# A change to a kernel

A Trainium2 kernel in Tile. Each change is traced through the code before it is run; then its result is given, and at the end why.

## The inputs

From the reference program:

~~~python
D_MODEL = 1024
BATCH = 1
SEQ = 256
DEPTH = 2
GRID_W = 64
CTX_LEN = 256
EPS = 1e-6
ROPE_BASE = 10000.0
ATTN_BLOCK = 128
A_HEADS = 4
A_DK = 128
A_DV = 128
A_WIDTH = A_HEADS * A_DK
HGRN_CHUNK = 16
B_HEADS = 4
B_HALF = 64
B_DV = 2 * B_HALF
B_WIDTH = B_HEADS * B_DV
EVEN_IN = 5 * A_WIDTH + 3 * B_WIDTH
C_HEADS = 16
C_KV_HEADS = 4
C_HEAD_DIM = 64
C_WINDOW = 128
ODD_IN = (C_HEADS + 2 * C_KV_HEADS) * C_HEAD_DIM
N_EXPERTS = 16
N_GROUPS = 4
EXPERTS_PER_GROUP = N_EXPERTS // N_GROUPS
TOP_K = 2
D_EXPERT = 1024
MOE_BLOCK = 128
N_EVEN = (DEPTH + 1) // 2
N_ODD = DEPTH // 2
F32 = jnp.float32
HEAD_DIM = 64
ATT_HEADS = D_MODEL // HEAD_DIM
ATT_WIDTH = ATT_HEADS * HEAD_DIM
ROT_DIM = HEAD_DIM // 4
ROPE_THETA = 500000.0
DILATED_PATTERNS = ((128, 1), (512, 4), (2048, 16))
MAX_REACH = 2048
Q_BLOCK = 128
SSM_WIDTH = D_MODEL // 2
SSM_GROUP = 16
SSM_GROUPS = SSM_WIDTH // SSM_GROUP
SSM_STATE = 64
POOL_WIDTH = 2 * D_MODEL
POOL_WINDOWS = (2, 4, 8, 16)
RMS_EPS = 1e-6
def setup_inputs(seed=0):
    out = dict(first_inputs(seed))
    for name, value in second_inputs(seed + 1).items():
        if name != "x":
            out[name + "_2"] = value
    return out
def setup_inputs(seed=0):
    import zlib
    import numpy as np
    out = dict(_drawn_inputs(seed))
    spreads = {}
    factors = {'hgrn_lb_logits': 8.0,
     'hgrn_onorm_g': 3.212,
     'swa_sink': 8.0,
     'ssm_a_re_2': 200.0,
     'ssm_glu_b_2': 8.0,
     'ssm_a_im_2': 33.768,
     'ssm_log_dt_2': 39.192,
     'ssm_b_re_2': 46.664,
     'ssm_b_im_2': 46.32,
     'ssm_c_re_2': 47.344,
     'ssm_c_im_2': 46.896}
    for name, (base, spread) in spreads.items():
        noise = np.random.default_rng([zlib.crc32(name.encode()), seed]).standard_normal(out[name].shape)
        drawn = base * np.exp(spread * noise) if base else spread * noise
        out[name] = __import__('jax').numpy.asarray(drawn.astype(out[name].dtype))
    for name, factor in factors.items():
        out[name] = (out[name] * factor).astype(out[name].dtype)
    return out
~~~

## The kernel

This version passes the check below. Parts that the changes do not touch are left out, as marked.

~~~python
import itertools
import math
from contextlib import ExitStack
import numpy as np
import concourse.bass as bass
import concourse.tile as tile
from concourse import mybir
from concourse._compat import with_exitstack
from concourse.bass import ds
F32 = mybir.dt.float32
F32R = mybir.dt.float32r
BF16 = mybir.dt.bfloat16
# ... lines 13 to 15 left out
OP = mybir.AluOpType
AX = mybir.AxisListType
P = 128
D = 1024
# ... lines 20 to 37 left out
    same = (i[:, None] // CH) == (i[None, :] // CH)
# ... lines 39 to 77 left out
class Kern:
    NW = 14
    NS = 3
    def __init__(self, ctx, tc, a, out, dbg=None):
# ... lines 82 to 84 left out
        self.R = ctx.enter_context(tc.tile_pool(name="R", bufs=1))
        self.W = ctx.enter_context(tc.tile_pool(name="W", bufs=self.NW))
        self.hl = ctx.enter_context(tc.tile_pool(name="hl", bufs=3))
# ... lines 88 to 92 left out
        on = C.tile([P, P], BF16, name="ones_b")
# ... lines 94 to 107 left out
    def consts(self):
# ... lines 109 to 111 left out
        tmp = self.R.tile([P, D], F32, name="ctmp", tag="big", bufs=5)
        at = 0
# ... lines 114 to 127 left out
    def unit(self, name, dt=F32):
        t = self.W.tile([P, 2048], dt, name=name, tag="w")
        if dt == F32:
            o = LAY["half"][0]
            with self.nc.allow_non_contiguous_dma("small"):
                self.nc.sync.dma_start(t[:, :1], self.a["const"][:, o:o + 1])
        else:
            self.nc.gpsimd.tensor_copy(t[:, :1], self.ident[:, :1])
        return t
# ... lines 137 to 149 left out
    def split(self, v, perm=False):
        nc = self.nc
        k, c = v.shape[1], v.shape[2]
        h = self.hl.tile([P, 1024], F32R, name="wh", tag="wh")[:, :k * c].rearrange("p (k c) -> p k c", k=k)
        l = self.hl.tile([P, 1024], F32R, name="wl", tag="wl")[:, :k * c].rearrange("p (k c) -> p k c", k=k)
# ... lines 155 to 166 left out
    def rows(self, W, K, c0, cn=512, perm=False):
# ... lines 168 to 183 left out
    def feat(self, outs, W, K, c0, x, xs, cn=512, perm=False, chk=False, it=None):
        for k, h, l in it or self.rows(W, K, c0, cn, perm):
            xh, xl = x(k)
            for i, o in enumerate(outs):
                cs = slice(i * P, (i + 1) * P)
                self.mm3(o, h[:, cs], l[:, cs], xh[:, xs], xl[:, xs], k == 0 and not (chk and i % 2), k == K - 1, chk)
    def tokm(self, outs, W, K, c0, x, ts, cn=512, chk=False):
# ... lines 191 to 195 left out
    def rsqrt(self, v, shape):
        nc, wk = self.nc, self.wk
# ... lines 198 to 202 left out
        for _ in range(3):
# ... lines 204 to 211 left out
        nc, wk = self.nc, self.wk
# ... lines 213 to 222 left out
    def rstd_of(self, ss, m, n=D, fac=None):
# ... lines 224 to 226 left out
        if fac is not None:
            for _ in range(2):
                nc.vector.tensor_tensor(v, v, fac, op=OP.mult)
        nc.vector.tensor_scalar(v, v, 1.0 / n, EPS, op0=OP.mult, op1=OP.add)
        return self.rsqrt(v, [P, m])
    def squares(self, t, c, big):
        nc, wk = self.nc, self.wk
        cs = slice(c * 512, (c + 1) * 512)
        j = wk.tile([P, 512], F32, name="sq", tag="yg", bufs=self.ygb)
        self.last_sq = nc.scalar.activation(j, self.X[t][:, cs], AF.Square, accum_out=self.nss[:, t, c:c + 1]).ins
        if not big:
            j = wk.tile([P, 512], F32, name="sqg", tag="yg", bufs=self.ygb)
            nc.vector.tensor_tensor(j, self.X[t][:, cs], self.gains[:, 0, cs], op=OP.mult)
            self.last_sq = nc.scalar.activation(j, j, AF.Square, accum_out=self.nss[:, 2 + t, c:c + 1]).ins
    def behind_norm(self):
        st = ExitStack()
        for i in (self.last_sq, self.last_dg):
            if i is not None:
# ... lines 245 to 260 left out
    def ada_setup(self):
        nc, wk, a = self.nc, self.wk, self.a
# ... lines 263 to 272 left out
        self.md = [self.tc.dram_tile([2, 4, D], F32, name="md%d" % l) for l in range(2)]
# ... lines 274 to 289 left out
        nc, wk, ps = self.nc, self.wk, self.ps
        M = self.C.tile([P, 512], F32, name="M", tag="M", bufs=1)
        ab, gf = self.ada_bias(layer, i, M)
        W = self.a["ada_w"][layer]
# ... lines 294 to 331 left out
    def mod_row(self, layer, r, v, tag, bufs=2, pool=None):
        t = (pool or self.wk).tile([P, D], F32, name="mr", tag=tag, bufs=bufs)
        self.nc.gpsimd.dma_start(t, self.md[layer][r, v:v + 1, :].to_broadcast([P, D]))
# ... lines 335 to 337 left out
    def norm_Ts(self, groups, hT, bank, ahead=None, pool=False, rstd=None):
        nc, wk = self.nc, self.wk
# ... lines 340 to 343 left out
        else:
            rstd = self.rstd_rows([x for g in groups for x in g[0]], D, [hT[1][:, 2 * j:2 * j + 2, sl[i]] for i in range(m) for j in range(4)])
# ... lines 346 to 361 left out
        for q, j in todo:
# ... lines 363 to 365 left out
            _, A, B, _ = groups[j][:4]
# ... lines 367 to 378 left out
    def router_prep(self, layer, NT):
        nc, ps, wk = self.nc, self.ps, self.wk
        nr = (NT + 1) // 2
        self.RG, self.rows2 = [], []
        self.SB = self.C.tile([P, 2, NE], F32, name="SB", tag="SB", bufs=1)
        sp = ps.tile([P, 2, NE], F32, name="sbp", tag="tp", bufs=self.tpb)
        for r in range(nr):
            u = self.W.tile([P, 2, D], F32, name="mrow", tag="w")
            for v in range(2):
                nc.sync.dma_start(u[:, v], self.md[layer][r, v + 1:v + 2, :].to_broadcast([P, D]))
            self.rows2.append(u)
# ... lines 390 to 395 left out
            nc.vector.tensor_reduce(s1, t.rearrange("p k e -> p e k"), axis=AX.X, op=OP.add)
# ... lines 397 to 400 left out
        self.NT = NT
    def router_half(self, c, lp, order):
        nc, ps, wk = self.nc, self.ps, self.wk
        cs = slice(c * 512, (c + 1) * 512)
# ... lines 405 to 407 left out
        for r in order:
            xt = wk.tile([P, 4, 256], F32, name="xrT", tag="g4", bufs=self.g4b)
            for i in range(2):
                X = self.X[2 * r + i]
                tp = ps.tile([P, 4, P], F32, name="tp", tag="tp", bufs=self.tpb)
                for k in range(4):
                    nc.tensor.transpose(tp[:, k, :], X[:, c * 512 + k * P:c * 512 + (k + 1) * P], self.ident)
                nc.scalar.copy(xt[:, :, i * P:(i + 1) * P], tp)
                j = wk.tile([P, 512], F32, name="sq", tag="t2", bufs=self.t2b)
                nc.scalar.activation(j, X[:, cs], AF.Square, accum_out=self.rss[:, 2 * r + i, c:c + 1])
            for j in range(4):
                nc.tensor.matmul(lp[32 * j:32 * j + 32, 256 * r:256 * r + 256], self.RG[r][:, c * 4 + j, :], xt[:, j, :],
# ... lines 420 to 430 stand in the diff
        ls = wk.tile([P, 512], F32, name="ls", tag="t2", bufs=self.t2b)
        nc.vector.tensor_copy(ls[:, :n], lp[:, :n])
        lt = ps.tile([P, 4, P], F32, name="lt", tag="tp", bufs=self.tpb)
        for t in range(NT):
# ... lines 435 to 437 left out
        nc.vector.tensor_scalar(v, v, 1.0 / D, EPS, op0=OP.mult, op1=OP.add)
# ... lines 439 to 442 left out
        nc.vector.tensor_reduce(self.lg, lt[:, :NT, :].rearrange("p t (j e) -> p t e j", j=4)[:, :, :NE, :], axis=AX.X, op=OP.add)
# ... lines 444 to 449 left out
    def layer0(self):
        nc, tc, a = self.nc, self.tc, self.a
        with ExitStack() as st:
# ... lines 453 to 456 left out
            hu = [[self.unit("hT%s%d" % (s, i), F32R) for i in range(2)] for s in "hl"]
            xs = []
            for t in range(4):
                x = self.R.tile([P, D], F32, name="xin", tag="big", bufs=5)
# ... lines 461 to 463 left out
            hk = [[v8(u) for u in p] for p in hu]
# ... lines 465 to 482 left out
            def first():
                nonlocal pre
                for n, _ in enumerate(self.ada_group(0, 0)):
                    if n == 6:
                        pre = itertools.chain([next(pre)], pre)
                HU.extend(v8(self.unit("hu%d" % h)) for h in range(4))
                HU.append(v8(self.unit("vh")))
                S.extend(self.unit("S%d" % d).rearrange("p (n c) -> p n c", n=16) for d in range(2))
# ... lines 491 to 497 left out
            def acc2(tag):
                return [ps.tile([P, 512], F32, name="mm", tag=tag, bufs=4 if tag == "up" else 2) for _ in range(2)]
# ... lines 500 to 512 left out
            Y = [self.R.tile([P, D], F32, name="Y", tag="big", bufs=5) for _ in range(4)]
# ... lines 514 to 518 left out
            def ev_g(t, cs, pm):
                s = wk.tile([P, 256], F32, name="sgg", tag="t2", bufs=self.t2b)
                nc.scalar.activation(s, pm, AF.Sigmoid)
                nc.vector.tensor_tensor(g[t][:, cs], pm, s, op=OP.mult)
# ... lines 523 to 528 left out
            tok_seg(1536, lambda t, cs, pm: nc.vector.tensor_copy(v[:, t, cs], pm))
# ... lines 530 to 543 left out
            tok_seg(3584, lambda t, cs, pm: nc.scalar.copy(va[:, t, cs], pm), "um")
# ... lines 545 to 553 left out
            self.X = []
            W2 = a["even_w_out"][0]
            for t in range(4):
                xt = self.R.tile([P, D], F32, name="xin", tag="big", bufs=5)
                src = a["x"][0] if t < 2 else a["ctx"][0]
                nc.scalar.dma_start(xt, src[(t % 2) * P:(t % 2 + 1) * P, :])
                self.X.append(xt)
            lp = None
            for c in range(2):
                cs = slice(c * 512, (c + 1) * 512)
                o = [ps.tile([P, 512], F32, name="mm", tag="mm" if c and t < 2 else "up", bufs=2 if c and t < 2 else 4) for t in range(4)]
                for k, h, l in self.rows(W2, 8, c * 512):
# ... lines 566 to 569 left out
                    if c == 0 and k == 3:
                        more(100)
                        self.hook = None
                        g1u = self.W.tile([P, 2, D], F32, name="g1", tag="w")
                        for r in range(2):
                            nc.sync.dma_start(g1u[:, r], self.md[0][r, 0:1, :].to_broadcast([P, D]))
# ... lines 576 to 580 left out
                for t in range(4):
                    tt = wk.tile([P, 512], F32, name="tt", tag="t2", bufs=self.t2b)
                    nc.vector.tensor_tensor(tt, o[t], g1[t // 2][:, cs], op=OP.mult)
                    (nc.gpsimd if c and t % 2 else nc.vector).tensor_tensor(self.X[t][:, cs], self.X[t][:, cs], tt, op=OP.add)
# ... lines 585 to 589 left out
        nc, wk = self.nc, self.wk
# ... lines 591 to 600 left out
        nc, wk, a = self.nc, self.wk, self.a
# ... lines 602 to 609 left out
    def hgrn(self, HU, v, Y, S2):
        nc, wk, ps, a = self.nc, self.wk, self.ps, self.a
# ... lines 612 to 633 left out
        for h in range(4):
            o_ps = None
            st = []
            for d in range(2):
# ... lines 638 to 686 left out
                for t in order:
                    cs = range(4) if d == 0 else range(3, -1, -1)
                    for c in cs:
# ... lines 690 to 715 left out
        nc, wk = self.nc, self.wk
        on = self.ong
# ... lines 718 to 720 left out
    def head_norm(self, y, gain, scale):
        nc, wk = self.nc, self.wk
        y3 = y.rearrange("p (h v) -> p h v", v=P)
        sq = wk.tile([P, 4, P], F32, name="hsq", tag="t2", bufs=self.t2b)
        nc.scalar.activation(sq, y3, AF.Square)
        ss = wk.tile([P, 4], F32, name="hss", tag="hss", bufs=2)
        nc.vector.tensor_reduce(ss, sq, axis=AX.X, op=OP.add)
# ... lines 728 to 731 left out
    def diff_attn(self, qT, kT, va, Y, more):
        nc, wk, ps, a = self.nc, self.wk, self.ps, self.a
# ... lines 734 to 739 left out
        nc.vector.tensor_reduce(e, pr, axis=AX.X, op=OP.add)
# ... lines 741 to 747 left out
        for t in range(4):
# ... lines 749 to 752 left out
            for h in range(4):
# ... lines 754 to 758 left out
                for m in range(2):
                    nc.vector.tensor_reduce(nm[:, m:m + 1], sp[m][:, :kn], axis=AX.X, op=OP.max)
# ... lines 761 to 779 left out
    def route(self, NT, CB):
# ... lines 781 to 791 left out
        nc.vector.tensor_reduce(gs,pr,axis=AX.X,op=OP.max)
        gm=w.tile([P,NT],F32,name="gm",tag="gm",bufs=1)
        nc.vector.tensor_reduce(gm,gs,axis=AX.X,op=OP.max)
# ... lines 795 to 797 left out
        nc.vector.tensor_reduce(gm,gs,axis=AX.X,op=OP.max)
# ... lines 799 to 807 left out
        for r in range(2):
            nc.vector.tensor_reduce(gm,sm,axis=AX.X,op=OP.max)
# ... lines 810 to 812 left out
            nc.vector.tensor_reduce(gm,o,axis=AX.X,op=OP.max)
# ... lines 814 to 833 left out
        nc.vector.tensor_reduce(mx,pp[:1,NT,:],axis=AX.X,op=OP.max)
# ... lines 835 to 845 left out
        def weights():
            nc.vector.tensor_reduce(wts,tmp,axis=AX.X,op=OP.add)
# ... lines 848 to 859 left out
        def rows_of(es):
# ... lines 861 to 870 left out
            nc.vector.tensor_reduce(tokf[:,es],ip[:,es,0:2],axis=AX.X,op=OP.add)
            nc.vector.tensor_reduce(wrow[:,es],ip[:,es,2:5],axis=AX.X,op=OP.add)
# ... lines 873 to 880 left out
        nc.vector.tensor_reduce(pl,tm2,axis=AX.X,op=OP.add)
        nc.vector.tensor_tensor(tm2,oh,consts['eid'][:,None,None,:].to_broadcast([P,2,NT,NE]),op=OP.mult)
        ex=w.tile([P,2,NT],F32,name="ex",tag="ex",bufs=1)
        nc.vector.tensor_reduce(ex,tm2,axis=AX.X,op=OP.add)
        inn=w.tile([P,2,NT],F32,name="inn",tag="inn",bufs=1)
        nc.vector.tensor_scalar(inn,pl,float(CB),None,op0=OP.is_lt)
        R=dict(idx=idx,wts=wts,cnt=cnt,mxi=mxi,ex=ex,pl=pl,inn=inn,tokf=tokf,wrow=wrow,oh=oh_)
        if CB==128:
# ... lines 889 to 896 left out
            R.update(dest=dest)
        return R
    def ffn(self, layer, NT, CB, rs, after, side=None):
        nc, tc, a = self.nc, self.tc, self.a
        wg, wu, wd = a["moe_w_gate"][layer], a["moe_w_up"][layer], a["moe_w_down"][layer]
        with ExitStack() as st:
            self.ps = ps = st.enter_context(tc.tile_pool(name="psM%d" % layer, bufs=1, space=bass.MemoryType.PSUM, reuse_waits="tile"))
            self.wk = wk = st.enter_context(tc.tile_pool(name="wkM%d" % layer, bufs=1, reuse_waits="tile"))
            big = CB == 128
            self.tpb = 2 if big else 1
            self.t2b = 2
            self.ygb = 4 if big else 2
            h2d = tc.dram_tile([NT * P, D], F32, name="h2d%d" % layer)
            xs = self.X[:NT]
            if big:
                yd = tc.dram_tile([(NE - self.NS) * CB + 1, D], F32, name="yd%d" % layer)
                z = wk.tile([1, D], F32, name="zrow", tag="yg", bufs=self.ygb)
                nc.vector.memset(z, 0.0)
                nc.gpsimd.dma_start(yd[(NE - self.NS) * CB:, :], z)
# ... lines 916 to 931 stand in the diff
                    nc.scalar.copy(b[1], h)
                    self.last_p = e.tensor_tensor(b[2], h, b[1], op=OP.subtract).ins
                    self.hb.append(b)
            tc.keep_in_program_order(nc.scalar.preload_act_table_set("silu_and_others"))
            R = self.route(NT, CB)
            g2u = self.W.tile([P, 2, D], F32, name="g2", tag="w")
            g2 = {}
            for i, r in enumerate(sorted(set(rs))):
                nc.sync.dma_start(g2u[:, i], self.md[layer][r, 3:4, :].to_broadcast([P, D]))
# ... lines 941 to 948 left out
                nc.vector.tensor_tensor(xs[t], xs[t], f, op=OP.add)
            def add_ps(t, c, o, n):
                if big:
                    if n % 2 == 0:
                        self.fs = wk.tile([P, 2, 512], F32, name="fs", tag="s", bufs=1)
                    f = self.fs[:, n % 2]
                else:
                    f = wk.tile([P, 512], F32, name="fs", tag="yg", bufs=self.ygb)
                cs = slice(c * 512, (c + 1) * 512)
                nc.vector.tensor_tensor(f, o, g2[rs[t]][:, cs], op=OP.mult)
                (nc.gpsimd if n % 2 else nc.vector).tensor_tensor(xs[t][:, cs], xs[t][:, cs], f, op=OP.add)
                self.squares(t, c, big)
            if not big:
                nc.gpsimd.tensor_tensor(self.fpg, self.fpg, self.preg[:, 0], op=OP.mult)
            self.nss = self.C.tile([P, 4, 2], F32, name="nss", tag="rss", bufs=1)
            over = lambda: self.overflow(NT, CB, wg, wu, wd, h2d, R, self.K, add1)
            if big:
                self.run_moe(NT, wg, wu, wd, h2d, yd, R, add, add_ps, over, after)
            else:
                self.run_small(NT, wg, wu, wd, R, add_ps, over, after, side)
    def preload(self, layer, n):
        self.pre = [self.wload(self.a["moe_w_gate"][layer][0], 2 * i, 2, 0, D) for i in range(n)]
    def gather(self, CB, h2d, idx, e, slot=0):
        nc, w, ps, ident = self.nc, self.wk, self.ps, self.ident
        if CB == 128:
            u = self.xu[slot % 2]
            xh, xl = u[:, 0], u[:, 1]
            xg = w.tile([P, D], F32, name="xg", tag="xg", bufs=1)
            nc.gpsimd.indirect_dma_start(out=xg[:], out_offset=None, in_=h2d[:, :], in_offset=bass.IndirectOffsetOnAxis(ap=idx[:, e:e + 1], axis=0))
            for q in range(2):
                tp = ps.tile([P, 4, P], F32, name="tp", tag="tp", bufs=self.tpb)
                for c in range(4):
                    nc.tensor.transpose(tp[:, c, :], xg[:, (q * 4 + c) * P:(q * 4 + c + 1) * P], ident)
                self.split_evac(xh[:, q * 4:q * 4 + 4, :], xl[:, q * 4:q * 4 + 4, :], tp)
            return (xh, xl)
        xT = w.tile([P, 8, CB], F32, name="xT", tag="xT", bufs=2)
        xg = w.tile([P, 512], F32, name="xg", tag="yg", bufs=self.ygb)
        nc.gpsimd.indirect_dma_start(out=xg[:], out_offset=None, in_=h2d.rearrange("t (h c) -> (t h) c", h=2), in_offset=bass.IndirectOffsetOnAxis(ap=idx[:, e:e + 1], axis=0))
        tp = ps.tile([P, 4, P], F32, name="tp", tag="tp", bufs=self.tpb)
        for c in range(4):
            nc.tensor.transpose(tp[:, c, :], xg[:, c * P:(c + 1) * P], ident)
        nc.vector.tensor_copy(xT.rearrange("p (h c) s -> p c h s", h=2), tp.rearrange("p c (h s) -> p c h s", h=2))
        return xT
    def mm(self, CB, out, x, load, mid=None):
        nc = self.nc
        for k0 in range(0, 8, 2):
# ... lines 995 to 997 left out
            for k in range(k0, k0 + 2):
                if CB == 128:
                    h, l = self.split(v[:, k - k0:k - k0 + 1])
                    for f in range(2):
                        cs = slice(f * 512, (f + 1) * 512)
                        self.mm3(out[:, f], x[0][:, k], x[1][:, k], h[:, 0, cs], l[:, 0, cs], k == 0, k == 7)
# ... lines 1004 to 1007 left out
    def gate(self, CB, xT, lg, mid=None):
        nc, w, ps = self.nc, self.wk, self.ps
        shp = [P, 2, 512] if CB == 128 else [P, 512]
        G = ps.tile(shp, F32, name="G", tag="G", bufs=1)
        self.mm(CB, G, xT, lg, mid)
        s = w.tile(shp, F32, name="s", tag="s", bufs=1 if CB == 128 else 2)
# ... lines 1014 to 1019 left out
    def up(self, CB, s, xT, lu):
        nc, ps = self.nc, self.ps
        U = ps.tile([P, 2, 512] if CB == 128 else [P, 512], F32, name="U", tag="U", bufs=1)
        self.mm(CB, U, xT, lu)
# ... lines 1024 to 1028 left out
    def gu(self, CB, xT, lg, lu):
        s = self.gate(CB, xT, lg)
        self.up(CB, s, xT, lu)
        return s
    def hidden_T(self, CB, s):
        nc, w, ps, ident = self.nc, self.wk, self.ps, self.ident
        if CB == 128:
            hT = (self.hu[:, 0], self.hu[:, 1])
# ... lines 1037 to 1041 left out
        else:
            hT = w.tile([P, 8, CB], F32, name="hTe", tag="hTe", bufs=2)
# ... lines 1044 to 1048 left out
    def down(self, CB, s, ld, store, wr=None, hT=None):
        nc, w, ps = self.nc, self.wk, self.ps
        hT = hT or self.hidden_T(CB, s)
        shp = [P, 2, 512] if CB == 128 else [P, 512]
        Y = ps.tile(shp, F32, name="Y", tag="Y", bufs=1)
        self.mm(CB, Y, hT, ld)
        if store is None:
            return Y
        y = w.tile(shp, F32, name="y", tag="yg", bufs=self.ygb)
        if wr is not None:
            nc.vector.tensor_scalar(y[:, 0], Y[:, 0], wr, None, op0=OP.mult)
            nc.scalar.mul(y[:, 1], Y[:, 1], wr)
        elif CB == 128:
            nc.vector.tensor_copy(y[:, 0], Y[:, 0])
            nc.scalar.copy(y[:, 1], Y[:, 1])
        else:
            nc.vector.tensor_copy(y, Y)
        store(y)
    def run_moe(self, NT, wg, wu, wd, h2d, yd, R, add, add_ps, over, after):
        nc, tc, w, ps, CB = self.nc, self.tc, self.wk, self.ps, P
        ld = lambda W: (lambda k: self.pre.pop(0) if self.pre else self.wload(W, k, 2, 0, D))
        order = list(range(2, NT)) + [0, 1]
        n0 = NE - self.NS
        ohT, ys = [], []
        def onehot(i):
            for t in range(NT):
                f = w.tile([P, 1], F32, name="tokt", tag="tokt", bufs=2)
                nc.vector.tensor_scalar(f, R["tokf"][:, n0 + i:n0 + i + 1], -float(P * t), None, op0=OP.add)
                nc.vector.tensor_scalar(ohT[0][:, i * NT + t], self.K["iota"], f, None, op0=OP.is_equal)
        def parts(i, c, Y):
            wr = R["wrow"][:, n0 + i:n0 + i + 1]
# ... lines 1080 to 1095 left out
        xT = self.gather(CB, h2d, R["idx"], 0, 0)
        s = self.gate(CB, xT, ld(wg[0]))
        for e in range(NE - 1):
            xn = self.gather(CB, h2d, R["idx"], e + 1, e + 1)
            self.up(CB, s, xT, ld(wu[e]))
            if e == NE // 2:
                self.late = [self.last_l, self.last_h, self.last_m, self.last_dma]
            xT = xn
            hT = []
            old = s
            s = self.gate(CB, xT, ld(wg[e + 1]), lambda: hT.extend(self.hidden_T(CB, old)))
            if e < n0:
                self.down(CB, None, ld(wd[e]), lambda y: nc.gpsimd.dma_start(yd[e * CB:e * CB + CB, :], y.rearrange("p h c -> p (h c)")),
                          R["wrow"][:, e:e + 1], hT)
            else:
                if e == n0:
                    got = [self.fetch(order[0], R, yd)]
                    for i, t in enumerate(order):
                        if i + 1 < NT:
                            got.append(self.fetch(order[i + 1], R, yd))
                        add(t, got[i])
                    ohT.append(self.W.tile([P, 16, P], F32R, name="ohT", tag="w"))
# ... lines 1118 to 1123 left out
        self.up(CB, s, xT, ld(wu[e]))
# ... lines 1125 to 1131 left out
        for c in range(2):
            cs = slice(c * 512, (c + 1) * 512)
            for i, v in enumerate(vs):
                h, l = self.split(v[:, :, cs])
# ... lines 1136 to 1143 left out
    def run_small(self, NT, wg, wu, wd, R, add_ps, over, after, side=None):
        nc, w, ps, CB = self.nc, self.wk, self.ps, 64
        ld = lambda W: (lambda k: self.pre.pop(0) if self.pre else self.wload(W, k, 2, 0, D))
        acc = [[ps.tile([P, 512], F32, name="acc", tag="acc", bufs=2 * NT) for _ in range(2)] for _ in range(NT)]
        tokt = w.tile([P, NT, NE], F32, name="tokt", tag="tokt", bufs=1)
        for t in range(NT):
            nc.vector.tensor_scalar(tokt[:, t], R["tokf"], -float(P * t), None, op0=OP.add)
        def rows(e):
            tp = ps.tile([P, 8, CB], F32, name="xp", tag="tp", bufs=self.tpb)
            for k in range(8):
                for i in range(3):
                    for t in range(NT):
                        nc.tensor.matmul(tp[:, k, :], self.hb[t][i][:, k * P:(k + 1) * P], R["oh"][:, t, e, :CB],
                                         start=(i == 0 and t == 0), stop=(i == 2 and t == NT - 1))
            xT = w.tile([P, 8, CB], F32, name="xT", tag="xT", bufs=2)
            self.last_v = nc.vector.tensor_copy(xT, tp).ins
            return xT
        def sums(e, Y):
            ohT = w.tile([P, NT, P], F32R, name="ohT", tag="ohT", bufs=2)
            for t in range(NT):
                nc.vector.tensor_scalar(ohT[:, t], self.K["iota"], tokt[:, t, e:e + 1], None, op0=OP.is_equal)
            yh = w.tile([P, 512], F32R, name="yh", tag="yh", bufs=2)
            yl = w.tile([P, 512], F32R, name="yl", tag="yl", bufs=2)
            wr = R["wrow"][:, e:e + 1]
            nc.scalar.mul(yh, Y, wr)
            nc.vector.scalar_tensor_tensor(yl, Y, wr, yh.bitcast(F32), op0=OP.mult, op1=OP.subtract)
            def f():
                for y in (yh, yl):
                    for t in range(NT):
                        for c in range(2):
                            r = slice(64 * c, 64 * c + 64)
                            nc.tensor.matmul(acc[t][c], ohT[r, t], y[r], start=(e == 0 and y is yh), stop=(e == NE - 1 and y is yl))
            return f
        xT = rows(0)
        s = self.gate(CB, xT, ld(wg[0]))
        pend = None
        for e in range(NE):
# ... lines 1181 to 1186 left out
            self.up(CB, s, xT, ld(wu[e]))
# ... lines 1188 to 1191 left out
            for _ in range(2):
# ... lines 1193 to 1201 left out
            xT = xn
# ... lines 1203 to 1212 left out
    def overflow(self, NT, CB, wg, wu, wd, h2d, R, consts, add):
        nc,w,tc=self.nc,self.wk,self.tc
        CO=NT*P-CB; nb=CO//CB
        with ExitStack() as late:
            for i in self.late:
                late.enter_context(tc.issue_after(i))
            mreg=nc.values_load(R['mxi'][:1,0:1],min_val=0,max_val=NT*P)
        with tc.If(mreg>CB):
            tabo=tc.dram_tile([NE*CO,1],I32,name="tabo%d"%CB); ydo=tc.dram_tile([NE*CO,D],F32,name="ydo%d"%CB)
            z=w.tile([P,D],F32,name="zo",tag="yg",bufs=self.ygb)
            nc.vector.memset(z,0.0)
            for i in range(NE*CO//P): nc.sync.dma_start(ydo[i*P:(i+1)*P,:],z)
            if CB==64:
                for t in range(NT):
                    h=w.tile([P,D],F32,name="ho",tag="yg",bufs=self.ygb)
                    nc.vector.tensor_tensor(h,self.hb[t][0],self.hb[t][1],op=OP.add)
                    nc.vector.tensor_tensor(h,h,self.hb[t][2],op=OP.add)
                    nc.sync.dma_start(h2d[t*P:(t+1)*P,:],h)
            zi=w.tile([P,NE*CO//P],I32,name="zi",tag="zi",bufs=1)
            nc.vector.memset(zi,0)
            nc.sync.dma_start(tabo.rearrange("(p c) one -> p (c one)",p=P),zi)
            tok=w.tile([P,4],I32,name="tok",tag="tok",bufs=1)
            nc.gpsimd.iota(tok,pattern=[[P,4]],base=0,channel_multiplier=1)
            o=w.tile([P,2,NT],F32,name="dof",tag="dof",bufs=1)
            nc.vector.scalar_tensor_tensor(o,R['ex'],float(CO),R['pl'],op0=OP.mult,op1=OP.add)
            nc.vector.scalar_tensor_tensor(o,R['inn'],float(BIG),o,op0=OP.mult,op1=OP.add)
            do=w.tile([P,2,NT],I32,name="do",tag="do",bufs=1)
            nc.vector.tensor_scalar(do,o,-float(CB),None,op0=OP.add)
            for r in range(2):
                for t in range(NT):
                    nc.gpsimd.indirect_dma_start(out=tabo[:,:],out_offset=bass.IndirectOffsetOnAxis(ap=do[:,r,t:t+1],axis=0),
                        in_=tok[:,t:t+1],in_offset=None,bounds_check=NE*CO-1,oob_is_err=False)
            self.ou=[self.unit("ou%d"%i) for i in range(4)]
            with tc.For_i(0,NE) as e:
                creg=nc.values_load(R['cnt'][:1,ds(e,1)],min_val=0,max_val=NT*P)
                with tc.For_i(0,nb) as b:
                    with tc.If(creg>(b+1)*CB):
                        self.block(CB,CO,e,b,wg,wu,wd,h2d,ydo,tabo,consts)
            for t in range(NT):
                f=None
                for r in range(2):
                    y=w.tile([P,D],F32,name="yg",tag="yg",bufs=self.ygb)
                    nc.vector.memset(y,0.0)
                    nc.gpsimd.indirect_dma_start(out=y[:],out_offset=None,in_=ydo[:,:],in_offset=bass.IndirectOffsetOnAxis(ap=do[:,r,t:t+1],axis=0),bounds_check=NE*CO-1,oob_is_err=False)
                    if r==0:
                        f=y
                        nc.vector.tensor_scalar(f,y,R['wts'][:,r,t:t+1],None,op0=OP.mult)
                    else:
                        nc.vector.scalar_tensor_tensor(f,y,R['wts'][:,r,t:t+1],f,op0=OP.mult,op1=OP.add)
# ... lines 1262 to 1264 left out
    def block(self, CB, CO, e, b, wg, wu, wd, h2d, yd, tab, consts):
# ... lines 1266 to 1274 left out
        def ld(W):
            V = W.rearrange("e (k p) c -> e p k c", p=P)
            def f(k):
                v = self.ou[k // 2].rearrange("p (k c) -> p k c", k=2)
# ... lines 1279 to 1281 left out
        xT = self.gather(CB, h2d, ix, 0)
        s = self.gu(CB, xT, ld(wg), ld(wu))
# ... lines 1284 to 1290 left out
    def fetch(self, t, R, yd):
        u = [self.wk.tile([P, D], F32, name="yg", tag="yg", bufs=self.ygb) for _ in range(2)]
        for r in range(2):
            self.nc.gpsimd.indirect_dma_start(out=u[r], out_offset=None, in_=yd[:, :],
                                              in_offset=bass.IndirectOffsetOnAxis(ap=R["dest"][:, r, t:t + 1], axis=0))
        return u
    def units1(self):
        v4 = lambda t: t.rearrange("p (k c) -> p k c", k=8)
        hT = [[v4(self.unit("h1%d%d" % (r, i), F32R)) for i in range(2)] for r in range(2)]
        kv = self.unit("kv1")
        self.l1 = (hT, kv[:, :1024].rearrange("p (k c) -> p k c", k=2), kv[:, 1024:].rearrange("p (t c) -> p t c", t=4),
                   v4(self.unit("q1")))
    def layer1(self):
        nc, tc, a = self.nc, self.tc, self.a
        with ExitStack() as st:
# ... lines 1306 to 1311 left out
            for r in (1, 0):
                self.norm_T(self.X[2 * r:2 * r + 2], self.AT[1, r], self.BT[1, r], hT[r], 0, rstd[:, 2 * r:2 * r + 2])
# ... lines 1314 to 1324 left out
            up = [ps.tile([P, 512], F32, name="mm", tag="up", bufs=4) for _ in range(4)]
            behind = self.behind_norm()
            for k, h, l in self.rows(W, 8, 1024):
                f, e = k == 0, k == 7
                for r in (1, 0):
                    xh, xl = hT[r][0][:, k], hT[r][1][:, k]
                    for i in range(2):
                        cs = slice(i * P, (i + 1) * P)
                        self.mm3(up[i][:, 256 * r:256 * r + 256], h[:, cs], l[:, cs], xh, xl, f and r == 1, e, True)
# ... lines 1334 to 1343 left out
            def queries(s):
                b = [ps.tile([P, 2, 256], F32, name="qb", tag="mm", bufs=2) for _ in range(2)]
# ... lines 1346 to 1353 left out
            def attend(s, t):
                pT = [self.W.tile([P, 4, 4, P], F32, name="pT", tag="w") for _ in range(2)]
                for i in range(4):
# ... lines 1357 to 1367 left out
                    for m in range(2):
                        nc.vector.tensor_reduce(nm[:, m:m + 1], sp[m], axis=AX.X, op=OP.max)
# ... lines 1370 to 1402 left out
            for c in range(2):
                cs = slice(c * 512, (c + 1) * 512)
                o = [ps.tile([P, 512], F32, name="mm", tag="up", bufs=4) for _ in range(2)]
                for q in range(2):
                    w = self.W.tile([P, 4, 512], F32, name="wch", tag="w")
                    for m in range(2):
                        nc.sync.dma_start(w[64 * m:64 * m + 64], W[q, m, :, :, cs])
# ... lines 1410 to 1421 left out
                for t in range(2):
                    tt = wk.tile([P, 512], F32, name="tt", tag="t2", bufs=self.t2b)
                    nc.vector.tensor_tensor(tt, o[t], g1[:, cs], op=OP.mult)
                    (nc.gpsimd if c and t else nc.vector).tensor_tensor(self.X[t][:, cs], self.X[t][:, cs], tt, op=OP.add)
# ... lines 1426 to 1430 left out
        nc, wk = self.nc, self.wk
# ... lines 1432 to 1456 left out
    def sincos_small(self, b, n):
        nc, wk = self.nc, self.wk
        tt = self.hl.tile([P, 1024], F32, name="sct", tag="wh")
# ... lines 1460 to 1486 left out
    def ssm_prep(self):
        nc, wk, ps, a = self.nc, self.wk, self.ps, self.a
        V = nc.vector
        self.Eu = [self.unit("rotE%d" % q) for q in range(4)]
        self.E = [u.rearrange("p (c j t) -> p c j t", c=2, j=4) for u in self.Eu]
        self.rho = self.C.tile([P, 16], F32, name="rho")
        big = lambda nm: self.R.tile([P, D], F32, name=nm, tag="big", bufs=5)
        v4 = lambda t: t.rearrange("p (c q i) -> p c q i", q=4, i=P)
# ... lines 1495 to 1501 stand in the diff
        ld = wk.tile([16, 2], F32, name="ldt", bufs=1)
        with nc.allow_non_contiguous_dma("small"):
            nc.gpsimd.dma_start(ld, a["ssm_log_dt_2"].rearrange("o (i g) -> (o i) g", g=2))
# ... lines 1505 to 1508 left out
        are, aim, ldt = (wk.tile([P, 16], F32, name="sp%d" % c, bufs=1) for c in range(3))
        for c, t in enumerate((are, aim, ldt)):
            V.tensor_copy(t, tp[:, c, :16])
        dt = self.exp_small(ldt, 16, t0[:, 640:])
        yield
        ar = wk.tile([P, 16], F32, name="ar", bufs=1)
        V.tensor_tensor(ar, are, dt, op=OP.mult)
        bb = t0[:, 384:512].rearrange("p (k i) -> p k i", k=8)
# ... lines 1517 to 1519 left out
        rho, em1 = self.exp_small(ar, 16, t0[:, 768:], minus1=True)
# ... lines 1521 to 1528 left out
        V.tensor_tensor(den, are, are, op=OP.mult)
# ... lines 1530 to 1533 left out
        V.tensor_tensor(cr, nr, are, op=OP.mult)
# ... lines 1535 to 1537 left out
        V.tensor_tensor(ci, ni, are, op=OP.mult)
# ... lines 1539 to 1542 left out
        tb = hl("pr1", "wl")
        tx = hl("pr2", "wl")
        B = [tb[:, 256 * c:256 * c + 256].rearrange("p (i h) -> p i h", i=16) for c in range(2)]
# ... lines 1546 to 1566 left out
        for c, nm in enumerate(("ssm_c_re_2", "ssm_c_im_2")):
            tc_ = hl("pr3", "wl")
# ... lines 1569 to 1581 left out
        E = self.E
# ... lines 1583 to 1585 left out
        c1 = t0[:, 512:640]
        V.tensor_scalar(c1, co, 1.0, None, op0=OP.add)
        for k in range(8):
            n = 2 ** k
            for q in range(4):
# ... lines 1591 to 1595 left out
                et = hl("pr4", "wl").rearrange("p (c j t) -> p c j t", c=2, j=4)
# ... lines 1597 to 1605 left out
    def post(self, o, g, out=None):
        nc, wk = self.nc, self.wk
        ss = wk.tile([P, 2, 2], F32, name="ss", tag="ss", bufs=2)
        for t in range(2):
            for c in range(2):
                j = wk.tile([P, 512], F32, name="sq", tag="t2", bufs=self.t2b)
# ... lines 1612 to 1614 left out
        nc.vector.tensor_scalar(v, v, 1.0 / D, EPS, op0=OP.mult, op1=OP.add)
        r = self.rsqrt(v, [P, 2])
        for t in range(2):
            for c in range(2):
                cs = slice(c * 512, (c + 1) * 512)
                y = wk.tile([P, 512], F32, name="yn", tag="t2", bufs=self.t2b)
                nc.vector.scalar_tensor_tensor(y, o[2 * t + c], r[:, t:t + 1], g[:, cs], op0=OP.mult, op1=OP.mult)
                (nc.gpsimd if c else nc.vector).tensor_tensor(self.X[t][:, cs], self.X[t][:, cs], y, op=OP.add)
                if out is not None:
                    (nc.scalar if c else nc.sync).dma_start(out[t * P:(t + 1) * P, cs], self.X[t][:, cs])
    def out_proj(self, o, W, k0, n, K, m, first, last):
        for i0 in range(k0, k0 + n, 2):
            w = self.wload(W, i0, 2, 0, D)
            for k in range(i0, i0 + 2):
                h, l = self.split(w[:, k - i0:k - i0 + 1])
                mh, ml = m(k)
                for t in range(2):
                    ts = slice(t * P, (t + 1) * P)
                    for c in range(2):
                        cs = slice(c * 512, (c + 1) * 512)
                        self.mm3(o[2 * t + c], mh[:, ts], ml[:, ts], h[:, 0, cs], l[:, 0, cs], first and k == k0, last and k == k0 + n - 1)
    def proj2(self, x, W, K, c0, tag, bufs):
        b = [self.ps.tile([P, 2, 256], F32, name="pj", tag=tag, bufs=bufs) for _ in range(2)]
        self.feat([b[i // 2][:, i % 2] for i in range(4)], W, K, c0, x, slice(0, 256), chk=True)
        return b
    def gains2(self):
        self.gains = self.W.tile([P, 2, D], F32, name="gains", tag="w")
        self.nc.sync.dma_start(self.gains[:, 0], self.a["final_norm_g"].rearrange("(o c) -> o c", o=1).to_broadcast([P, D]))
        self.nc.sync.dma_start(self.gains[:, 1], self.a["post_norm_2"][0:1, :].to_broadcast([P, D]))
    def units2(self):
        v8 = lambda t: t.rearrange("p (k c) -> p k c", k=8)
        self.e2 = [v8(self.unit("h2%d" % i, F32R)) for i in range(2)], v8(self.unit("ug")), v8(self.unit("ms", F32R))
    def even2(self):
        nc, tc, a = self.nc, self.tc, self.a
        with ExitStack() as st:
# ... lines 1650 to 1658 left out
            xs = self.X[:2]
# ... lines 1660 to 1677 left out
            ma = [v8(self.unit("ma%d" % i, F32R)) for i in range(2)]
            for s in range(2):
# ... lines 1680 to 1685 left out
                o = [ps.tile([P, 512], F32, name="pv", tag="pj", bufs=4) for _ in range(2)]
# ... lines 1687 to 1694 left out
            o = [ps.tile([P, 512], F32, name="yo", tag="pj", bufs=4) for _ in range(4)]
# ... lines 1696 to 1698 left out
    def dil_pair(self, j, qT, kT, v, ga, dil, ma):
        nc, wk, ps = self.nc, self.wk, self.ps
# ... lines 1701 to 1709 left out
        for m in range(2):
            for t in range(2):
                o, n = cols[t]
                nc.vector.tensor_tensor(pe[:, m, o:o + n], sp[m][:, o:o + n], dil[:, t * 256:t * 256 + n], op=OP.add)
                nc.vector.tensor_reduce(nm[:, 2 * m + t:2 * m + t + 1], pe[:, m, o:o + n], axis=AX.X, op=OP.max)
# ... lines 1715 to 1746 left out
    def ssm(self, uT, gs, mh):
        nc, wk, ps, a = self.nc, self.wk, self.ps, self.a
# ... lines 1749 to 1756 left out
        for q in range(4):
            yp = ps.tile([P, 256], F32, name="yps", tag="yp", bufs=1)
            zs = []
            for j in range(4):
# ... lines 1761 to 1765 left out
                E = self.E[q]
                cs, sn = (E[:, c, j, None, :].to_broadcast([P, 2, 256]) for c in range(2))
                m1 = wk.tile([P, 2, 256], F32, name="m1", tag="t2", bufs=self.t2b)
                m2 = wk.tile([P, 2, 256], F32, name="m2", tag="t2", bufs=self.t2b)
                V.tensor_tensor(m1, bu, cs, op=OP.mult)
# ... lines 1771 to 1778 left out
                nc.gpsimd.tensor_tensor(zc, z, cs, op=OP.mult)
# ... lines 1780 to 1797 left out
    def odd2(self):
        nc, tc, a = self.nc, self.tc, self.a
        with ExitStack() as st:
# ... lines 1801 to 1805 left out
            hT = [v8(self.unit("h3%d" % i, F32R)) for i in range(2)]
            self.norm_T(self.X[:2], self.preg[:, 1], None, hT, 0)
# ... lines 1808 to 1812 left out
            pg = self.R.tile([P, D], F32, name="postg", tag="big", bufs=5)
            nc.gpsimd.dma_start(pg, a["post_norm_2"][1:2, :].to_broadcast([P, D]))
            W, W2 = a["odd_w_in_2"][0], a["odd_w_out_2"][0]
            o = None
            def inputs(g):
                ug = v8(self.unit("ug%d" % g))
# ... lines 1819 to 1886 left out
~~~

## The check

Each version is built for the chip and then run in the instruction-level simulator with its race detector on. The run must end, and the outputs must be finite and agree with the reference within bounds. A version can fail by a data race, a semaphore race, a deadlock, NaN or inf, wrong values, a read of memory that it has not written, or a refusal by the build. The simulator fills memory that was never written with NaN and refuses most reads of bytes that still belong to an earlier tile. Tile gives a tile its slot at its first write; tiles of one tag take their slots in the order in which the code first writes them, while other ready work may be reordered; a deadlock over slots is found when the kernel is built. The race detector takes semaphore waits and drains, with what follows from them, as order. Queue order serves between TensorE's matmuls and transposes, except in the row-tile case below; on another engine it does not order a compute instruction's write after an earlier compute instruction's read, whatever the distance. It also counts as data races, when nothing orders them, two engines on one PSUM bank and 32-partition quadrant, reads included; two matmuls from different row tiles of one tiling mode into one bank and quadrant; and two Pool instructions in which different Q7 cores both read or both write the same 16 partitions, the cores being counted from each operand's start partition. A wait on an engine's compute instruction covers its earlier compute instructions. Most reads of SBUF or PSUM bytes last written under another tensor's name are refused, padding included.

## Change 1, to the kernel above

~~~diff
--- before.py
+++ after.py
@@ -420,11 +420,15 @@
                                  start=first, stop=c == 1, skip_group_check=True)
             first = False
     def x_gain(self, NT):
-        self.XG = [self.W.tile([P, 2, D], F32, name="xg", tag="w") for _ in range((NT + 1) // 2)]
+        if True:
+            u = [self.W.tile([P, 2, D], F32, name="xg", tag="w") for _ in range((NT + 1) // 2)]
+            self.XG = [u[t // 2][:, t % 2] for t in range(NT)]
+        else:
+            self.XG = [self.R.tile([P, D], F32, name="xg", tag="big", bufs=5) for _ in range(NT)]
         for c in range(2):
             cs = slice(c * 512, (c + 1) * 512)
             for t in range(NT):
-                self.nc.gpsimd.tensor_tensor(self.XG[t // 2][:, t % 2, cs], self.X[t][:, cs], self.rows2[t // 2][:, 1, cs], op=OP.mult)
+                self.nc.gpsimd.tensor_tensor(self.XG[t][:, cs], self.X[t][:, cs], self.rows2[t // 2][:, 1, cs], op=OP.mult)
     def router_end(self, lp):
         nc, ps, wk, NT = self.nc, self.ps, self.wk, self.NT
         n = NT * P
@@ -916,16 +920,18 @@
                 self.xu = [self.unit("xu%d" % i, F32R).rearrange("p (b k c) -> p b k c", b=2, k=8) for i in range(2)]
                 self.hu = wk.tile([P, 2, 8, P], F32R, name="hu", bufs=1)
             self.hb = []
+            if not big:
+                hb = [self.hl.tile([P, 2, D], BF16, name="hb", tag="wh") for _ in range(3)]
+                hb = [u[:, i] for u in hb for i in range(2)]
             for t in range(NT):
-                h = self.XG[t // 2][:, t % 2]
+                h = self.XG[t]
                 with tc.issue_after(self.last_af):
                     nc.scalar.mul(h, h, self.rstd[:, t:t + 1])
                 nc.gpsimd.tensor_tensor(h, h, self.rows2[t // 2][:, 0], op=OP.add)
                 if big:
                     nc.scalar.dma_start(h2d[t * P:(t + 1) * P, :], h)
                 else:
-                    u = self.W.tile([P, 4, D], BF16, name="hb", tag="w")
-                    b = [u[:, i] for i in range(3)]
+                    b = hb[3 * t:3 * t + 3]
                     e = nc.gpsimd if t else nc.vector
                     nc.scalar.copy(b[0], h)
                     e.tensor_tensor(h, h, b[0], op=OP.subtract)
@@ -1495,7 +1501,7 @@
         self.LB = v4(big("LB"))
         self.LC = (v4(big("LCa")), v4(big("LCb")))
         hl = lambda nm, tag: self.hl.tile([P, 1024], F32, name=nm, tag=tag)
-        t0 = hl("pr0", "wh")
+        t0 = hl("pr0", "wl")
         raw = t0[:16, :384].rearrange("p (c i) -> p c i", c=3)
         nc.gpsimd.dma_start(raw[:, 0].rearrange("i (g p) -> i g p", g=2), a["ssm_a_re_2"][0].rearrange("(i g) p -> i g p", g=2))
         nc.gpsimd.dma_start(raw[:, 1].rearrange("i (g p) -> i g p", g=2), a["ssm_a_im_2"][0].rearrange("(i g) p -> i g p", g=2))
~~~

### Trace

1. The diff, in order.
- Hunk 1 (`x_gain`): `self.XG` becomes a list of NT views `u[t // 2][:, t % 2]` over the same `"w"` tiles. The `else` branch is dead. The gpsimd product writes `self.XG[t][:, cs]`.
- Hunk 2 (`ffn`): `h = self.XG[t]`. For `not big`, `hb` leaves pool `W` (tag `"w"`, [P,4,D] bf16, one per t) for three [P,2,D] bf16 tiles of pool `hl`, tag `"wh"`, flattened to six views. `b = hb[3*t:3*t+3]`.
- Hunk 3 (`ssm_prep`): `t0` moves from tag `"wh"` to tag `"wl"`. Pool `hl` has `bufs=3`, so each tag has three slots.

2. Hunk 1. For t = 0..3 the views are u0[:,0], u0[:,1], u1[:,0], u1[:,1], and `[:, cs]` on each equals the old `[:, t % 2, cs]`. Addresses, first writes and the writer's engine are unchanged, and `h = self.XG[t]` is the same view as before. This hunk closes.

3. Size of `hb`. 2 × 1024 × 2 B = 4096 B per partition, the same as `wh` at 1024 × 4 B. The slot does not grow, and pool `W` loses two live tiles.

4. Indices of `hb`. The small path reads `self.nss[:, 2 + t]` in a [P,4,2] tile, so NT ≤ 2, and six views suffice.
- t=0: b = u0[:,0], u0[:,1], u1[:,0].
- t=1: b = u1[:,1], u2[:,0], u2[:,1].
The writers are `nc.scalar.copy(b[0], h)`, `nc.scalar.copy(b[1], h)` and `e.tensor_tensor(b[2], h, b[1], op=OP.subtract)`. All six views are written under the name `hb` before `rows(0)` reads `self.hb[t][i][:, k*P:(k+1)*P]`. First writes come in the order u0, u1, u2. The operands are bf16 SBUF, element-aligned, and legal for scalar, vector, gpsimd and TensorE.

5. Lifetime of `hb`. `rows(e)` reads b[0..2] for both t, so it touches u0, u1 and u2. It is called as `xT = rows(0)` and, through `xT = xn` in `for e in range(NE)`, for later experts; the call itself is in lines 1181 to 1201, left out. `overflow` also reads `self.hb[t][0..2]` under `if CB==64`. So all three `"wh"` slots (3 of 3) are held from the `ffn` prologue to the last expert or later. Does any other `"wh"` tile get its first write in that window, ahead of something those readers need?

6. First candidate: `split`, which takes `wh` and `wl`. In `mm` the call `h, l = self.split(...)` sits under `if CB == 128`. `run_small` has `CB = 64`, and `gate`, `up`, `down` go through `mm`, while `hidden_T` takes tag `"hTe"`. No printed small-path line calls `split` in the window. Later `split` calls in `even2` wait only for the release of `hb`, which is a delay and not a cycle.

7. Second candidate: `side`. `run_small` takes `side` and has `for _ in range(2):` inside the expert loop. `ssm_prep` is a generator (`yield`), and hunk 3 moves `t0` off `"wh"` in the same change. The stepping lines (1193 to 1201) and the caller are left out. The printed signature and the paired edit point to `ssm_prep` being traced two steps per expert, which the next steps follow.

8. Tag `"wl"` in `ssm_prep` after hunk 3: `t0`, `tb = hl("pr1","wl")`, `tx = hl("pr2","wl")`, `tc_ = hl("pr3","wl")` twice, `et = hl("pr4","wl")` 8 × 4 = 32 times.
- `t0` is live to the end: `c1 = t0[:, 512:640]` feeds the k loop. Slot 0.
- `tb` and `tx` take slots 1 and 2, so 3 of 3 are held.
- The first `tc_` needs `tb` or `tx` released. Their readers are in lines 1546 to 1566, ahead of the `tc_` loop. Whether either is read after it is in left-out lines.
- `et` for (k=0,q=0), (k=0,q=1), …, (k=7,q=3) rotates over two slots, each released by its own readers.
The tag is full but no printed line closes a cycle on it.

9. Did hunk 3 clear every `"wh"` user out of the side work? It did not touch `sincos_small`: `tt = self.hl.tile([P, 1024], F32, name="sct", tag="wh")`. `ssm_prep` builds `bb = t0[:, 384:512]` as [P,8,16] and later uses `co` in `V.tensor_scalar(c1, co, 1.0, ...)`, with `c1` 128 wide. That fits a `sincos_small` call on the 128 angles in lines 1517 to 1528, which are left out. The suffix `_small` is shared with `exp_small`, which `ssm_prep` calls twice.

10. Counting `"wh"` slots in the window.
- Before the change: `t0` + `sct` = 2 of 3.
- After: u0, u1, u2 = 3 of 3, and `sct` is a fourth.
`sct` gets a slot only when one `hb` tile is released, which needs every `rows(e)` to `e = 15` and the `overflow` block. Waiting alone would be a delay. Is it a cycle?

11. A cycle needs a later expert instruction tied behind the stalled chain. The rule that tiles of one tag are first written in code order supplies such ties.
- After `sct`, the side work forms `cr`, `ci`, the `B` products, `LB`, `LC` and `E`. It holds `t0` and then the other `"wl"` slots.
- `ssm_prep` uses PSUM `tp` (`V.tensor_copy(t, tp[:, c, :16])`), and the small path has `self.tpb = 1`. `LB` has the form [p,c,q,128] and follows from `B` and `cr`, `ci`. A `"tp"` transpose for it depends on the sine and cosine values.
- That `tp` tile is written in code at some expert, before `xp` (tag `"tp"`) of a later call `rows(e+1)`.
The chain is then: `rows(e+1)` waits for the side's `tp` first write, which waits for `sct`, which waits for an `hb` release, which waits for `rows(15)`. The tag on that transpose is in left-out lines 1546 to 1581. The single-slot `"tp"` tag and the four slot-seekers on three `"wh"` slots are printed.

12. Remaining places. Every new view is written before it is read (step 4), and Tile draws the waits for u1, whose halves come from vector (t=0, b[2]) and scalar (t=1, b[0]) on disjoint bytes. The gpsimd operands for t=1 all start at partition 0, so each core keeps its own 16 partitions. No arithmetic changes.

13. Weighing. Hunk 1, the sizes and the indices close. The `"wl"` tag is full but unproven as a fault. The `"wh"` tag is fully held by `hb` through the whole expert loop while `sct` still asks for it, and the single `"tp"` slot ties later `rows` calls behind that request. Such a cycle does not depend on the schedule and is met at build, before any race or value check. A pass would need `sincos_small` to run outside the window or nothing shared behind it. The forecast is a deadlock over slots found by the build.

Verdict before the run: it deadlocks (chance of passing: 30 in 100).

### Result

The version deadlocked.

~~~text
DeadlockException: Deadlock detected!
Tile pr3_12450 (needed by I-12451, InstDMACopy from kernel.py::1576) is waiting for a slot of tag 'wl' of pool 'hl' (bufs=3); all of that tag's slots are held by pr0_12008, pr1_12269, pr2_12270.
Tile sct_12071 (needed by I-12072, InstTensorScalarPtr from kernel.py::1469) is waiting for a slot of tag 'wh' of pool 'hl' (bufs=3); all of that tag's slots are held by hb_11487, hb_11488, hb_11489.
Tile ohT_12772 (needed by I-12773, InstTensorScalarPtr from kernel.py::1170) is waiting for a slot of tag 'ohT' (without tag= or offset=, a tile's tag is its name) of pool 'wkM1' (bufs=2); all of that tag's slots are held by ohT_12358, ohT_12565.
Tile wch_12547 (needed by I-12548, InstDMACopy from kernel.py::148) is waiting for a slot of tag 'w' of pool 'W' (bufs=14); all of that tag's slots are held by g2_11687, rotE0_11996, rotE1_11998, rotE2_12000, rotE3_12002, wch_12334, wch_12340, wch_12346, wch_12352, wch_12507, wch_12513, wch_12519, wch_12532, wch_12541.
If the tiles on a line above must be live at the same time, raise bufs= for their tag or give some of them another tag.
  line 1889, in kernel: with tile.TileContext(nc) as tc:
~~~

## Trying a fix

Steps 9 and 10 found it: the message's second line has `sct_12071` asking for `"wh"` with `hb_11487`, `hb_11488` and `hb_11489` holding all three slots. `sct` needs a slot outside `hl`; tag `"w"` qualifies, since `hb` left two of its slots.

~~~diff
--- before.py
+++ after.py
@@ -1463,5 +1463,5 @@
     def sincos_small(self, b, n):
         nc, wk = self.nc, self.wk
-        tt = self.hl.tile([P, 1024], F32, name="sct", tag="wh")
+        tt = self.W.tile([P, 1024], F32, name="sct", tag="w")
         T = lambda nm: tt[:, n * "khqscSC".index(nm):n * "khqscSC".index(nm) + n]
         V = nc.vector
~~~

`sct` no longer asks for `"wh"`. In the window tag `"w"` then keeps `g2`, four `rotE` tiles and `sct`, six slots where the passing version kept seven with its two `hb` tiles, and no pool grows. The remaining risk is `pr3` on `"wl"`: `pr0` stays, so `pr1` or `pr2` must end before it. That likely holds once the sines arrive, as `B` feeds `LB` first, but left-out lines decide it. Chance of passing: 77 in 100.

The patched version passed the check.

The run confirms that a slot outside `"wh"` for `sct` ends the deadlock, and that `t0` can stay on `"wl"`; the patched version was not run on a chip. The forecast's view of `B` and `LB` guessed at left-out lines. The patch cures the fault for the check. It gives back one of the two `"w"` slots that `hb` freed. `bufs=4` on `hl` would take 8192 B more per partition for its two printed tags, untried.

## Why change 1 failed

The rule comes from the code and the message: a tile needs a free slot of its tag, and a slot returns only after the holder's last access, write or read, here a read. Here the holders' last readers sit at the end of the expert loop or in `overflow`, while the waiting tile belongs to side work interleaved with that loop. The message does not name the edge that ties the loop behind the side work.

The full `"wl"` tag was no second fault: it clears once the side work can go on. In the original kernel `hb` lived in `W`, which left `"wh"` to `t0` and `sct`.

On a chip. The build stops while the instructions are being ordered, so no program exists and nothing reaches a chip.

The trace in hindsight. Step 10 decided it: three `hb` tiles fill `"wh"` and `sct` is a fourth. Step 4 has one false word: the small path writes `self.nss[:, 2 + t]` through `accum_out` and does not read it in the printed lines; the bound NT ≤ 2 stands.

Steps 5, 7 and 9 rested on left-out lines; the wait of `sct` on the `hb` tiles settles that `sincos_small` runs in that window. Step 11 guessed the closing tie, "`rows(e+1)` waits for the side's `tp` first write". The message lists no wait on `"tp"`; the loop's listed waits are `ohT` and `"w"`, so that link, which step 13 repeats as settled, is unconfirmed.

Step 8's doubt is settled: the patched version keeps `t0` on `"wl"` and passes, so that tag does not deadlock by itself.

To carry over. When long-lived tiles move onto a shared pool tag, count them against `bufs` and list every other tile of that tag first written before their last reader, including those in helpers and in interleaved side work. If the holders fill the tag, check whether that last reader can end up behind the waiting tile.
